# A change to a kernel

A Trainium2 kernel in raw Bass. Each change is traced through the code before it is run; then its result is given, and at the end why.

## The inputs

From the reference program:

~~~python
D_MODEL = 1024
BATCH = 1
SEQ = 512
DEPTH = 2
HEAD_DIM = 64
ATTN_HQ = 8
ATTN_HKV = 2
ATTN_GROUP = ATTN_HQ // ATTN_HKV
WINDOW = 128
ATTN_BLOCK = 128
ROT_DIM = HEAD_DIM // 4
ROPE_THETA = 500000.0
DN_H = 4
DN_DK = 64
DN_DV = 64
DN_CONV = 4
DN_CHUNK = 64
CV_GROUPS = 4
CV_C = CV_GROUPS * HEAD_DIM
CV_K = 31
ATTN_QW = ATTN_HQ * HEAD_DIM
ATTN_KVW = ATTN_HKV * HEAD_DIM
DN_KW = DN_H * DN_DK
DN_VW = DN_H * DN_DV
D_MIX = ATTN_QW + DN_VW + CV_C
IN_SIZES = (ATTN_QW, ATTN_KVW, ATTN_KVW, DN_KW, DN_KW, DN_VW, DN_H, DN_H, DN_VW, 2 * CV_C)
N_IN = ATTN_QW + 2 * ATTN_KVW + 2 * DN_KW + 2 * DN_VW + 2 * DN_H + 2 * CV_C
D_FF = 2816
N_EXPERTS = 8
TOP_K = 2
D_FF_EXPERT = 1024
N_DENSE = (DEPTH + 1) // 2
N_MOE = DEPTH // 2
EPS = 1e-6
kernel_name = 'hymba_style_swa_deltanet_conformer_moe_adaln'
~~~

The reference program's inputs, by name, type and shape:

~~~text
x: float32 [1, 512, 1024]
c: float32 [1, 1024]
positions: int32 [1, 512]
ada_w: float32 [2, 2, 1024, 3072]
ada_b: float32 [2, 2, 3072]
norm_mix_g: float32 [2, 1024]
norm_ffn_g: float32 [2, 1024]
w_in: float32 [2, 1024, 2312]
attn_sinks: float32 [2, 8]
dn_conv_w: float32 [2, 4, 768]
dn_a_log: float32 [2, 4]
dn_dt_bias: float32 [2, 4]
dn_norm_g: float32 [2, 64]
cv_dw_w: float32 [2, 31, 256]
cv_dw_b: float32 [2, 256]
cv_ln_g: float32 [2, 256]
cv_ln_b: float32 [2, 256]
w_out: float32 [2, 1024, 1024]
ffn_w_gate: float32 [1, 1024, 2816]
ffn_w_up: float32 [1, 1024, 2816]
ffn_w_down: float32 [1, 2816, 1024]
router_w: float32 [1, 1024, 8]
router_b: float32 [1, 8]
moe_w_gate: float32 [1, 8, 1024, 1024]
moe_w_up: float32 [1, 8, 1024, 1024]
moe_w_down: float32 [1, 8, 1024, 1024]
final_norm_g: float32 [1024]
~~~

## The kernel

This version passes the check below. Parts that the changes do not touch are left out, as marked.

~~~python
import numpy as np
import concourse.bass as bass
from concourse import mybir
from contextlib import ExitStack
F32 = mybir.dt.float32
F32R = mybir.dt.float32r
I32 = mybir.dt.int32
ALU = mybir.AluOpType
ACT = mybir.ActivationFunctionType
AX = mybir.AxisListType
P = 128
D = 1024
S = 512
DC = D // P
DEPTH = 2
# ... lines 16 to 21 left out
CV_K = 31
D_FF = 2816
FC = D_FF // P
NE = 8
FE = 1024 // P
N_IN_TILES = 18
# ... lines 28 to 49 left out
T_IN = [0, 70 + 16]
T_OUT = [18, 70 + 16 + 18]
# ... lines 52 to 55 left out
NT = 24
NUN = NT // 2
RING = 12
PAIRS = NB * NT // 2
UNITS = [("g", 0, 0), ("g", 0, 4), ("u", 0, 0), ("u", 0, 4), ("g", 1, 0), ("g", 1, 4), ("u", 1, 0), ("u", 1, 4),
         ("d", 0, 0), ("d", 1, 0), ("d", 0, 4), ("d", 1, 4)]
KD = FC // 2
U_IN = [1, 1 + 9 + 4 + 22 + 4]
U_OUT = [1 + 9, U_IN[1] + 9]
# ... lines 65 to 68 left out
G_IN, G_GATE, G_FFN, G_END = 8, 12, 20, 48
ORDER = [DK, DK + 1, DQ, DQ + 1, DV, DV + 1, CB, CB + 1, CA, CA + 1, V0, K0, Q0, Q0 + 1, Q0 + 2, Q0 + 3, DZ, DZ + 1]
I_CB, I_CA, I_V, I_K, I_Q, I_DZ = 6, 8, 10, 11, 12, 16
# ... lines 72 to 146 left out
def trunk(nc, xT, consts, params, pos, ada, w8, w11, wm, outT):
    ctx = ExitStack()
    with ctx:
        def sb(name, shape, dt=F32, stack=ctx):
            return stack.enter_context(nc.sbuf_tensor(name, [P] + shape, dt))
        sems = {}
        def sem(name):
            if name not in sems:
                sems[name] = ctx.enter_context(nc.semaphore(name))
            return sems[name]
# ... lines 157 to 160 left out
            hhi = sb("hhi", [DC, S], F32R, stack=room)
# ... lines 162 to 164 left out
        hlo = sb("hlo", [DC, S], F32R)
        mod = sb("mod", [96])
# ... lines 167 to 170 left out
        rstd = sb("rstd", [S])
        cact = sb("cact", [DC])
        with ExitStack() as room:
            raw = sb("raw", [2, KD * P], stack=room)
            whi = sb("whi", [2, KD * P], F32R, stack=room)
            wlo = sb("wlo", [2, KD * P], F32R, stack=room)
# ... lines 177 to 230 left out
        adac = scr[:, 17 * 1024:18 * 1024].rearrange("p (j n) -> p j n", j=4)
        def adar(g):
            at = (5, 7, 9, 11, 19, 21, 23, 5)[g] if g < G_IN else 13 + 2 * (g % 2)
            return scr[:, at * 1024:(at + 2) * 1024]
        def ada_ring(g):
            return (0, 1, 2, 3, 6, 7, 8, 0)[g] if g < G_IN else g % 2
        def ada_landed(engine, g):
            if g < G_IN:
                engine.wait_ge(sem(f"landed{ada_ring(g)}"), 32 if g == 7 else 16)
            else:
                engine.wait_ge(sem(f"landed{ada_ring(g)}"), 16 * (2 - g % 2 + (g - G_IN) // 2) + 16)
# ... lines 242 to 245 left out
        ps = ctx.enter_context(nc.psum_tensor("ps", [P, 8, 512], F32))
        def C(name, rows=P):
            lo, hi = C_COLS[name]
            return cst[0:rows, lo:hi]
        def PR(name, n=0, w=1, rows=P):
            lo, _ = P_COLS[name]
            return par[0:rows, lo + n:lo + n + w]
# ... lines 253 to 264 left out
        def side(ap, n):
            return ap[:, n * S:(n + 1) * S]
# ... lines 267 to 271 left out
        ST = unit(11)[:, 0:7 * 128].rearrange("p (n a j) -> p n a j", n=7, a=2)
        EX = [side(unit(3 + a // 2), a % 2).rearrange("p (c k) -> p c k", c=2) for a in range(4)]
        PT = [side(unit(9 + a // 2), a % 2).rearrange("p (c k q) -> p c k q", c=2, k=2) for a in range(4)]
        OSQ, ORMS, YD = unit(5), unit(6), unit(12)
# ... lines 276 to 279 left out
        UT, CY, ZT = unit(22), unit(23), unit(24)
# ... lines 281 to 292 left out
        def tile_of(kind):
            if kind < K0:
                return QT[kind]
            return {K0: KT, V0: VT, CB: side(CY, 0), CB + 1: side(CY, 1), DZ: side(ZT, 0), DZ + 1: side(ZT, 1)}[kind]
        def conv_in(i):
            return VV[:, i - 4, :] if i >= 4 else QK[:, i // 2, i % 2, :]
        def by_pe(g):
# ... lines 300 to 306 stand in the diff
            def load_ada(g):
                if g == G_IN:
                    sp.wait_ge(sem("sincos"), 2)
                if g == 7:
                    sp.wait_ge(sem("ada_used"), 1)
                elif g >= G_IN + 2:
                    sp.wait_ge(sem("ada_acc"), summed(g - 2))
                sp.dma_start(adar(g), ada[g, :, :]).then_inc(sem(f"landed{ada_ring(g)}"), 16)
            def load_ada_half(g, half):
                if g == G_FFN:
                    sp.wait_ge(sem("ylo_ready"), 6)
                elif half == 0:
                    sp.wait_ge(sem("ada_hstep"), 7 * (g - 1 - G_FFN) + 4)
                else:
                    sp.wait_ge(sem("ada_acc"), summed(g - 1))
                sp.dma_start(adah[:, half, :], ada[g, :, half * 1024:half * 1024 + 1024])\
                    .then_inc(sem(f"landed{4 + half}"), 16)
            def load_tile(g):
                if g >= 2:
                    sp.wait_ge(sem("lo_ready"), g - 1)
                wide = T_DN0 <= g < T_DN0 + 16
                at = g if g < T_DN0 else g - 16
                for first in (T_IN[0], T_IN[1] - 16):
                    if first <= at < first + N_IN_TILES:
                        at = first + ORDER[at - first]
# ... lines 332 to 382 left out
            sp.wait_ge(sem("ylo_ready"), 6 * DEPTH)
# ... lines 384 to 456 left out
        def _(pe):
# ... lines 458 to 466 left out
                    ins.then_inc(sem("ada_used"), 1)
                    return
                pe.wait_ge(sem("ada_acc"), summed(g))
# ... lines 470 to 472 left out
                ins.then_inc(sem("ada_used"), 1)
            def square_sum(s, k):
                pe.wait_ge(sem("sq_ready"), 8 * s + k + 1)
                ins = pe.matmul(ps[:, 2, :], C("ones"), squares_of(s)[:, k, :], start=(k == 0), stop=(k == DC - 1))
                if k == DC - 1:
                    ins.then_inc(sem("ssum_ready"), 1)
# ... lines 479 to 486 left out
                    pe.wait_ge(sem("lo_ready"), g + 1)
# ... lines 488 to 496 left out
                    ins.then_inc(sem("tile_done"), 1)
            def first_pair(g, h_done):
                pe.wait_ge(sem("lo_ready"), g + 2)
# ... lines 500 to 508 left out
                            ins.then_inc(sem("tile_done"), 1)
            def tile(g, slot, b, rhs_hi, rhs_lo, k0, kn, start, stop, chunk=None):
                part(g, slot, b, rhs_hi, rhs_lo, k0, range(kn), True, True, chunk, start, stop)
            for layer in range(DEPTH):
# ... lines 513 to 629 left out
                def absorb():
                    pe.wait_ge(sem("uw_ready"), v)
                    for hd, m, cp, u, cr, pr in units():
                        at = hd // 2 * 8 + 4 * cp + m
# ... lines 634 to 636 left out
                def scan_step(n):
# ... lines 638 to 642 left out
                        pe.wait_ge(sem("state_ready"), 7 * layer + n)
# ... lines 644 to 658 left out
                    pe.wait_ge(sem("state_ready"), 7 * v)
# ... lines 660 to 675 left out
                                pe.wait_ge(sem("o_chunks"), 8 * layer + 2 * m + hp)
# ... lines 677 to 682 left out
                            of_chunk(hp, 0, 2 * m + 1).then_inc(sem("o_chunks"), 1)
                def output_sums():
                    pe.wait_ge(sem("o_read"), v)
# ... lines 686 to 688 left out
                def rotate(c):
                    pe.wait_ge(sem("tile_copied"), 6 * layer + (2 if c == 4 else c + 3))
                    pe.wait_ge(sem("vtok_ready"), v)
                    if c != 4:
                        pe.wait_ge(sem("roped"), 5 * layer + c + 1)
                    pe.matmul(ps[:, 6, :], C("rot"), KT if c == 4 else QT[c], start=True, stop=True)\
                        .then_inc(sem("rot_done"), 1)
# ... lines 696 to 701 left out
                middle = {2: [lambda: norm_sum(0)], 3: [lambda: norm_sum(1)], 4: [lambda: norm_sum(2), keys_in_tokens],
                          5: [lambda: norm_sum(3)], 6: [columns, lambda: exponents(0)], 7: [lambda: query_scale(1)],
                          14: [solve], 15: [absorb]}
                after = {5: [combine_rows], 6: [lambda: query_scale(0), lambda: exponents(1)], 7: [gram],
                         8: [lambda: values_in_tokens(0)]}
                for lv in range(1, 6):
                    middle.setdefault(I_INV + lv - 1, []).append(lambda lv=lv: inverse_x(lv))
# ... lines 709 to 721 stand in the diff
                        pe.wait_ge(sem("bank_free1"), U_IN[layer])
                        first_pair(T_IN[layer], 16 * layer)
                        gates_of_tokens()
                    elif t == 1:
                        pass
                    elif t in middle:
                        part(*args, range(0, 4), True, False)
                        for piece in middle[t]:
                            piece()
                        part(*args, range(4, 8), False, True)
                    else:
# ... lines 733 to 746 stand in the diff
                    ins.then_inc(sem("scores_done"), 1)
                def probs_turned(i):
# ... lines 749 to 756 left out
                    ins.then_inc(sem("pt_done"), 1)
                def attend(i):
# ... lines 759 to 765 stand in the diff
                        for kb in range(first, 2):
                            ins = pe.matmul(ps[:, 4, at:at + 64], PT[i % 4][:, c, kb, :],
                                            VTOK[:, n - 1 + kb, 64 * a:64 * a + 64], start=(kb == first), stop=(kb == 1))
                    ins.then_inc(sem("pv_done"), 1)
                def out_turned(n):
                    pe.wait_ge(sem("on_ready"), 4 * layer + n + 1)
                    if n:
                        pe.wait_ge(sem("ylo_ready"), LO_OF[layer][n - 1])
                    else:
                        pe.wait_ge(sem("state_ready"), 7 * v)
                    for c in range(4):
                        ins = pe.transpose(ps[:, 5, c * P:(c + 1) * P], ON[:, c * P:(c + 1) * P], C("ident"))
                    ins.then_inc(sem("ot_done"), 1)
                def conv_sum(src, waited, done):
                    pe.wait_ge(sem(waited), v)
# ... lines 781 to 828 stand in the diff
                if layer == 1:
                    summed_squares(3)
                else:
                    square_sum(s, DC - 1)
                if layer == 0:
                    for j in range(2):
                        pe.wait_ge(sem(f"bank_free{j}"), U_GU0)
                    first_pair(T_GU0, 8)
                    for i in range(1, FC):
                        for j in range(2):
                            pe.wait_ge(sem(f"bank_free{j}"), U_GU0 + i)
# ... lines 840 to 842 left out
                    for n in range(DC):
                        pe.wait_ge(sem(f"bank_free{n % 2}"), U_DN0 + n // 2)
# ... lines 845 to 849 left out
                            pe.wait_ge(sem("mod_ready"), 6)
# ... lines 851 to 853 left out
                else:
# ... lines 855 to 911 left out
                    pe.wait_ge(sem("mod_ready"), 8)
                    feature_row(mod[:, 88:96], 6)
                    for b in range(NB):
                        for t in range(NT):
                            what, half, k0 = UNITS[t // 2]
# ... lines 917 to 943 left out
                    def out_turned(c):
                        pe.wait_ge(sem("final_norm"), c + 1)
                        for k in range(DC):
                            ins = pe.transpose(ps[:, 2 * c + k // 4, (k % 4) * P:(k % 4) * P + P],
                                               yg[:, c, 1, k * P:(k + 1) * P], C("ident"))
                        ins.then_inc(sem("out_turned"), 1)
# ... lines 950 to 959 left out
        def _(act):
            count = {}
            def mark(ins, name, n=1):
                count[name] = count.get(name, 0) + n
                ins.then_inc(sem(name), 1)
                act.wait_ge(sem(name), count[name])
            def split(g):
                slot = g % 2
                width = KD * P if T_DN0 <= g < T_DN0 + 16 else DC * P
                act.wait_ge(sem(f"tile_in{slot}"), 16 * (g // 2) + 16)
                if g >= 2:
                    act.wait_ge(sem("tile_done"), g - 1)
                act.activation(whi[:, slot, 0:width], raw[:, slot, 0:width], ACT.Copy).then_inc(sem("hi_ready"), 1)
            def square(s, k):
                act.activation(squares_of(s)[:, k, :], x[:, k, :], ACT.Square).then_inc(sem("sq_ready"), 1)
# ... lines 975 to 988 left out
            def residual_done(first, n):
                act.wait_ge(sem(f"bank_free{n % 2}"), first + n // 2 + 1)
# ... lines 991 to 1004 left out
            act.wait_ge(sem("mod_ready"), 2)
            def high(q):
# ... lines 1007 to 1013 left out
            for layer in range(DEPTH):
                v = layer + 1
                shifted(2 * layer)
                def free(t):
                    return sem(f"bank_free{t % 2}")
# ... lines 1019 to 1028 left out
                    act.activation(LN8, ps[0:8, 6, :], ACT.Ln, bias=C("eps", 8)).then_inc(sem("ln_ready"), 1)
# ... lines 1030 to 1039 left out
                def decays(kind, out):
                    act.wait_ge(sem("spread_done"), 2 * layer + kind + 1)
                    for u in range(NU):
                        ins = act.activation(cmp(out)[:, u, :], two(2 + 2 * kind)[:, u, :], ACT.Exp,
                                             bias=colb[:, u % 4, u // 4:u // 4 + 1])
# ... lines 1045 to 1048 left out
                def values_scaled(par):
                    act.wait_ge(sem("vtok_done"), 2 * layer + par + 1)
                    for u in range(8 * par, 8 * par + 8):
                        ins = act.activation(VBKBG[:, u, 0:64], ps[:, 6, u % 8 * 64:u % 8 * 64 + 64], ACT.Copy,
                                             scale=cole[:, u % 4, 2, u // 4:u // 4 + 1])
                    ins.then_inc(sem("vb_ready"), 1)
                def x_out(lv):
# ... lines 1056 to 1060 left out
                    act.activation(cmp(XX), two(2), ACT.Copy).then_inc(sem("xs_ready"), 1)
                def solved():
                    act.wait_ge(sem("uw_done"), v)
                    act.activation(UW, four_banks(), ACT.Copy).then_inc(sem("uw_ready"), 1)
                def values_by_token():
                    act.wait_ge(sem("vt_done"), v)
                    act.activation(VTOK, ps[:, 6, :].rearrange("p (n d) -> p n d", n=4), ACT.Copy)\
                        .then_inc(sem("vtok_ready"), 1)
                def absorbed():
# ... lines 1070 to 1081 stand in the diff
                        x_out(t - I_INV + 1)
                        if t == 9:
                            values_scaled(1)
# ... lines 1085 to 1108 left out
                        act.wait_ge(sem("tile_done"), T_IN[layer] + t + 1)
# ... lines 1110 to 1121 left out
                def exps(i):
                    p, at = i // 4 % 2, i // 2 % 2 * 4 + i % 2 * 2
                    lo = P if i < 4 else 0
                    act.wait_ge(sem("mx_ready"), STEPS * layer + i + 1)
                    for c in range(2):
                        ins = act.activation(EX[i % 4][:, c, lo:256], EX[i % 4][:, c, lo:256], ACT.Exp,
                                             bias=negm[p][:, at + c:at + c + 1], accum_out=rsum[p][:, at + c:at + c + 1])
# ... lines 1129 to 1131 left out
                def turned(i):
# ... lines 1133 to 1136 left out
                    act.activation(PT[i % 4][:, :, lo:2, :],
                                   ps[:, 2 + i % 2, :].rearrange("p (c k q) -> p c k q", c=2, k=2)[:, :, lo:2, :],
                                   ACT.Copy).then_inc(sem("pt_ready"), 1)
                def attended(n):
                    act.wait_ge(sem("ot_done"), 4 * layer + n + 1)
# ... lines 1142 to 1190 stand in the diff
                rms(s)
                if layer == 0:
                    act.wait_ge(sem("mod_ready"), 5)
# ... lines 1194 to 1197 left out
                if layer == 0:
                    for i in range(FC):
                        split(T_GU0 + 2 * i + 2)
                        act.wait_ge(sem("tile_done"), T_GU0 + 2 * i + 1)
                        act.wait_ge(sem("bank_free1"), U_GU0 + i)
                        act.activation(sg[:], ps[:, 0, :], ACT.Silu).then_inc(sem("bank_free0"), 1)
                        split(T_GU0 + 2 * i + 3)
                        act.wait_ge(sem("bank_free1"), U_GU0 + i + 1)
                        act.activation(ghi[:, i:i + 1, :], gt[:].unsqueeze(1), ACT.Copy).then_inc(sem("ghi_ready"), 1)
# ... lines 1207 to 1216 left out
                    act.wait_ge(sem("mod_ready"), 8)
# ... lines 1218 to 1274 left out
                        act.wait_ge(sem("out_turned"), c + 1)
# ... lines 1276 to 1296 left out
        def _(dve):
            count = {}
            here = [0]
            def link(ins):
                here[0] += 1
                ins.then_inc(sem("dve_step"), 1)
                dve.wait_ge(sem("dve_step"), here[0])
            def mark(ins, name):
                count[name] = count.get(name, 0) + 1
                ins.then_inc(sem(name), 1)
                dve.wait_ge(sem(name), count[name])
            def tt(out, a, b, op=ALU.mult):
                return dve.tensor_tensor(out, a, b, op)
            def stt(out, a, s, b, op0=ALU.mult, op1=ALU.add):
                return dve.scalar_tensor_tensor(out=out, in0=a, scalar=s, in1=b, op0=op0, op1=op1)
            def split(g):
                slot = g % 2
                width = KD * P if T_DN0 <= g < T_DN0 + 16 else DC * P
                dve.wait_ge(sem("hi_ready"), g + 1)
                dve.tensor_tensor(wlo[:, slot, 0:width], raw[:, slot, 0:width], whi[:, slot, 0:width].bitcast(F32),
                                  ALU.subtract).then_inc(sem("lo_ready"), 1)
# ... lines 1318 to 1331 left out
            def modulation(lo, hi, s0=0, s1=0):
                mark(tt(mod[:, lo:hi], ps[:, 7, lo:hi], PR("adab", lo, hi - lo), ALU.add), "mod_ready")
                if s1 > s0:
                    mark(stt(sclg[:, s0:s1, :], mod[:].rearrange("p (s t k) -> p s t k", s=4, t=3)[:, s0:s1, 1, :], 1.0,
                             PR("ng", DC * s0, DC * (s1 - s0)).rearrange("p (s k) -> p s k", s=s1 - s0), ALU.add, ALU.mult),
                         "mod_ready")
            def square_added(s, k):
                dve.wait_ge(sem("sq_ready"), 8 * s + k + 1)
                if k > 1:
                    dve.wait_ge(sem("sq_added"), 6 * (s - 2) + k - 1)
                sq = squares_of(s)
# ... lines 1343 to 1349 stand in the diff
                    ada_landed(dve, g)
                for k in range(DC):
                    for g in gs:
                        j = g % 4
                        w = adar(g)[:, k * 256:(k + 1) * 256]
                        if k == 0:
                            ins = ada_first(g, w)
                        else:
# ... lines 1358 to 1363 stand in the diff
                for k in range(4 * half, 4 * half + 4):
                    w = adah[:, half, (k - 4 * half) * 256:(k - 4 * half) * 256 + 256]
                    if k == 0:
                        dve.wait_ge(sem("ada_used"), g - 1)
# ... lines 1368 to 1371 left out
                    ins.then_inc(sem("ada_acc") if k == DC - 1 else sem("ada_hstep"), 1)
# ... lines 1373 to 1383 left out
            dve.wait_ge(sem("ada_used"), G_IN)
# ... lines 1385 to 1393 left out
            for layer in range(DEPTH):
# ... lines 1395 to 1412 left out
                    dve.wait_ge(sem("tile_done"), T_IN[layer] + t + 1)
                    o, src = conv_in(t), ps[:, t % 2, :]
                    if t == 0 and layer == 0:
                        dve.wait_ge(sem("ada_used"), G_IN)
# ... lines 1417 to 1462 left out
                    dve.wait_ge(sem("tile_done"), T_IN[layer] + t + 1)
# ... lines 1464 to 1466 left out
                def roped(c):
                    q = KT if c == 4 else QT[c]
                    at = 5 * layer + (1 if c == 4 else c + 2)
                    dve.wait_ge(sem("rot_done"), at)
                    link(tt(ROTT, ps[:, 6, :], sinb[:]))
                    link(tt(q, q, cosb[:]))
                    mark(tt(q, q, ROTT, ALU.add), "roped")
# ... lines 1474 to 1477 left out
                def taps(m):
                    for _ in range(min(m, len(tap_list))):
# ... lines 1480 to 1484 left out
                        else:
                            dve.wait_ge(sem(f"tap{n}"), CV_K * layer + d)
                            ins = stt(o[:, d:], src[:, :S - d], w, o[:, d:])
                        ins.then_inc(sem(f"tap{n}"), 1)
                def state(n):
# ... lines 1490 to 1496 stand in the diff
                        mark(ins, "state_ready")
                def queries_less_absorbed():
                    dve.wait_ge(sem("wk_done"), v)
                    dve.wait_ge(sem("np_ready"), v)
                    for hp in range(2):
                        q = side(QG, hp).rearrange("p (m c j) -> p c m j", m=4, c=2)
# ... lines 1503 to 1509 stand in the diff
                    if t >= 13:
                        roped((4, 0, 1, 2, 3)[t - 13])
                    if t < 6:
                        short_conv(t)
                    if I_INV <= t < I_INV + 5:
# ... lines 1515 to 1522 stand in the diff
                        rows_end()
                    if t == 7:
# ... lines 1525 to 1534 left out
                    if layer == 0 and t in (6, 9):
                        ada_groups((G_IN + (2 if t == 6 else 3),))
                    if 10 <= t < 15:
                        taps((3, 3, 3, 4, 6)[t - 10])
                    if t == 15:
# ... lines 1540 to 1555 stand in the diff
                    ex = EX[i % 4][:, :, lo:256]
                    dve.wait_ge(sem("scores_done"), STEPS * layer + i + 1)
# ... lines 1558 to 1567 left out
                def normed(n):
# ... lines 1569 to 1579 left out
                def attended(n):
                    dve.wait_ge(sem("yhi_ready"), LO_OF[layer][n])
                    tt(hlo[:, 0:4, n * P:(n + 1) * P], ps[:, 5, :].rearrange("p (c q) -> p c q", c=4),
# ... lines 1583 to 1646 stand in the diff
                inverse(s)
                scaled(s)
# ... lines 1649 to 1651 left out
                if layer == 0:
                    dve.wait_ge(sem("xs_cleared"), 16 * NB)
                    for i in range(FC):
# ... lines 1655 to 1657 left out
                        dve.wait_ge(sem("tile_done"), T_GU0 + 2 * i + 2)
                        dve.wait_ge(sem("bank_free0"), U_GU0 + i + 1)
                        dve.wait_ge(sem("glo_ready"), i + 1)
                        tt(gt[:], ps[:, 1, :], sg[:]).then_inc(sem("bank_free1"), 1)
                        dve.wait_ge(sem("ghi_ready"), i + 1)
                        tt(glo[:, i, :], gt[:], ghi[:, i, :].bitcast(F32), ALU.subtract).then_inc(sem("glo_ready"), 1)
# ... lines 1664 to 1666 left out
                            dve.wait_ge(sem("ada_used"), G_FFN + FC)
# ... lines 1668 to 1675 left out
                    dve.wait_ge(sem("ada_used"), G_END)
                    modulation(2 * G_FFN + 8, 2 * G_END, 2, 4)
                else:
# ... lines 1679 to 1791 left out
                    def normed(c):
                        dve.wait_ge(sem("rms_ready"), 4 + c + 1)
                        dve.wait_ge(sem("htok_ready"), 8)
                        link(dve.reciprocal(rt[:, 88 + c:89 + c], rt[:, 84 + c:85 + c]))
                        stt(yg[:, c, 1, :], yg[:, c, 0, :], rt[:, 88 + c:89 + c], frow[:, 1, :], ALU.mult, ALU.mult)\
                            .then_inc(sem("final_norm"), 1)
# ... lines 1798 to 1805 left out
def _tiles(w):
    k, n = w.shape
    return w.reshape(k // P, P, n // P, P).transpose(2, 1, 0, 3).reshape(n // P, P, k)
def kernel(**inputs):
# ... lines 1810 to 1812 left out
    q_cols = np.concatenate([np.r_[c * 64:c * 64 + 64, (c + 4) * 64:(c + 4) * 64 + 64] for c in range(4)])
    db0 = 512 + 256 + 768
    in_cols = np.concatenate([q_cols, np.arange(512, db0), np.arange(db0 + 8, 2312)])
    out_rows = np.concatenate([q_cols, np.arange(512, 1024)])
# ... lines 1817 to 1823 stand in the diff
    tiles.append(np.zeros((2, P, D), np.float32))
    w8 = np.concatenate(tiles)
    which = {"g": a["moe_w_gate"][0], "u": a["moe_w_up"][0], "d": a["moe_w_down"][0]}
    wm = np.stack([which[m][:, k * P:(k + 4) * P, f * S:(f + 1) * S].reshape(NE, 4, P, S).transpose(0, 2, 1, 3)
# ... lines 1828 to 1845 left out
    put("dng", np.tile(a["dn_norm_g"].T, (2, 1)))
# ... lines 1847 to 1863 left out
~~~

## The check

Each version is built for the chip and then run in the instruction-level simulator with its race detector on. The run must end, and the outputs must be finite and agree with the reference within bounds. A version can fail by a data race, a semaphore race, a deadlock, NaN or inf, wrong values, a read of memory that it has not written, or a refusal by the build. The simulator fills memory that was never written with NaN and refuses most reads of bytes that still belong to an earlier tile.

## Change 1, to the kernel above

~~~diff
--- before.py
+++ after.py
@@ -300,7 +300,10 @@
             return g in BY_PE
         def summed(g):
             return g + 1 - sum(p < g for p in BY_PE)
-        LO_OF = [[6 * layer + at for at in (1, 3, 5, 6)] for layer in range(DEPTH)]
+        LO_OF = [[6 * layer + at for at in (1, 2, 3, 4)] for layer in range(DEPTH)]
+        I_FILL = I_DZ
+        FILL_BANK = (4, 6)
+        OUT_BANK = (0, 1, 3, 4, 0, 1, 0, 1)
         block = ctx.enter_context(nc.Block())
         @block.sync
         def _(sp):
@@ -709,13 +712,9 @@
                     after.setdefault(I_INV + lv - 1, []).append(lambda lv=lv: inverse_y(lv))
                 middle[9].append(lambda: values_in_tokens(1))
                 middle[11].append(values_turned)
-                for c in range(5):
+                for c in range(4):
                     after.setdefault(12 + c, []).append(lambda c=c: rotate((4, 0, 1, 2, 3)[c]))
-                middle[16] = [lambda: scan_step(0)]
-                after[16].insert(0, lambda: scan_step(1))
-                middle[17] = [lambda: scan_step(2)]
-                after[17] = [lambda: scan_step(3)]
-                for t in range(N_IN_TILES):
+                for t in range(I_FILL):
                     pe.wait_ge(sem(f"bank_free{t % 2}"), U_IN[layer] + t // 2)
                     args = (T_IN[layer] + t, t % 2, t % 2, hhi, hlo, 0)
                     if t == 0:
@@ -733,14 +732,14 @@
                         part(*args, range(DC), True, True)
                     for piece in after.get(t, []):
                         piece()
-                pe.wait_ge(sem("roped"), 5 * v)
                 def scores(i):
                     n, r, b = i // 4, slice(64 * (i // 2 % 2), 64 * (i // 2 % 2) + 64), i % 2
                     lo = P if n == 0 else 0
                     if i >= 2:
                         pe.wait_ge(sem("mx_ready"), STEPS * layer + i - 1)
                     else:
-                        pe.wait_ge(sem(f"bank_free{b}"), U_IN[layer] + 9)
+                        pe.wait_ge(sem("roped"), 5 * layer + 3 + 2 * b)
+                        pe.wait_ge(sem(f"bank_free{b}"), U_IN[layer] + 8)
                     for c in range(2):
                         ins = pe.matmul(ps[:, b, c * 256 + lo:c * 256 + 256], QT[2 * b + c][r, n * P:(n + 1) * P],
                                         KT[r, (n - 1) * P + lo:(n + 1) * P], start=True, stop=True)
@@ -759,7 +758,9 @@
                     n, a, b = i // 4, i // 2 % 2, i % 2
                     first = 1 if n == 0 else 0
                     pe.wait_ge(sem("pt_ready"), STEPS * layer + i + 1)
-                    if i % 4 == 0 and n:
+                    if i == 0:
+                        pe.wait_ge(sem("bank_free0"), U_IN[layer] + 9)
+                    elif i % 4 == 0:
                         pe.wait_ge(sem("on_ready"), 4 * layer + n)
                     for c in range(2):
                         at = (2 * b + c) * P + a * 64
@@ -781,48 +782,85 @@
                     for n in range(2):
                         ins = pe.matmul(ps[:, 6, :], C("ones"), side(src, n), start=(n == 0), stop=(n == 1))
                     ins.then_inc(sem(done), 1)
+                def gate_tile(js):
+                    for j in js:
+                        t, k = I_FILL + j // DC, j % DC
+                        if k == 0:
+                            pe.wait_ge(sem("lo_ready"), T_IN[layer] + t + 1)
+                        w_hi = whi[:, t % 2, k * P:(k + 1) * P]
+                        w_lo = wlo[:, t % 2, k * P:(k + 1) * P]
+                        o = ps[:, FILL_BANK[j // DC], :]
+                        pe.matmul(o, w_hi, hhi[:, k, :], start=(k == 0), stop=False)
+                        pe.matmul(o, w_hi, hlo[:, k, :], start=False, stop=False)
+                        ins = pe.matmul(o, w_lo, hhi[:, k, :], start=False, stop=(k == DC - 1))
+                        if k == DC - 1:
+                            ins.then_inc(sem("tile_done"), 1)
+                if layer == 0:
+                    for g in range(G_IN, G_GATE):
+                        ada_sum(g)
+                scan_step(0)
+                gate_tile(range(0, 3))
+                rotate(3)
+                gate_tile(range(3, 5))
                 scores(0)
+                gate_tile(range(5, 6))
                 scores(1)
+                gate_tile(range(6, 8))
+                pieces = {0: (8, 10), 1: (10, 12), 2: (12, 13), 3: (13, 14), 4: (14, 15), 5: (15, 16)}
                 for i in range(STEPS):
                     if i + 2 < STEPS:
                         scores(i + 2)
                     probs_turned(i)
                     if i:
                         attend(i - 1)
-                    if i in (0, 2, 4):
-                        scan_step(4 + i // 2)
-                    if i == 1:
-                        conv_sum(CY, "taps_done", "cmean_done")
-                    if i == 3:
-                        conv_sum(UT, "csq_ready", "cvar_done")
-                    if i % 4 == 1 and i > 4:
-                        out_turned(i // 4 - 1)
-                    if i == 6:
-                        pe.wait_ge(sem("crms_ready"), v)
+                    if i < 6:
+                        scan_step(i + 1)
+                        gate_tile(range(*pieces[i]))
+                    if i == 7:
+                        pe.wait_ge(sem("bank_free1"), U_IN[layer] + 9)
                         outputs()
                     if i == 9:
                         output_sums()
+                    if i == 11:
+                        pe.wait_ge(sem("osq_ready"), 2 * v)
+                        conv_sum(CY, "taps_done", "csum_done")
+                    if i % 4 == 1 and i > 4:
+                        out_turned(i // 4 - 1)
                 attend(STEPS - 1)
-                if layer == 0:
-                    pe.wait_ge(sem("crms_ready"), 1)
-                    for g in range(G_IN, G_GATE):
-                        ada_sum(g)
+                conv_sum(UT, "csq_ready", "csum_done")
                 s = 2 * layer + 1
-                pe.wait_ge(sem("ylo_ready"), 6 * v - 1)
-                part(T_OUT[layer], 0, 0, hhi, hlo, 0, range(4, 8), True, False)
+                def out_half(w, n, high):
+                    if n % 2 == 0:
+                        pe.wait_ge(sem("lo_ready"), T_OUT[layer] + w + 1)
+                    for k in range(4):
+                        at = n % 2 * 4 * P + k * P
+                        w_hi, w_lo = whi[:, w % 2, at:at + P], wlo[:, w % 2, at:at + P]
+                        o, r = ps[:, OUT_BANK[n], :], (4 if high else 0) + k
+                        pe.matmul(o, w_hi, hhi[:, r, :], start=(not high and k == 0), stop=False)
+                        pe.matmul(o, w_hi, hlo[:, r, :], start=False, stop=False)
+                        ins = pe.matmul(o, w_lo, hhi[:, r, :], start=False, stop=(high and k == 3))
+                    if n % 2:
+                        ins.then_inc(sem("tile_done"), 1)
+                    elif high:
+                        ins.then_inc(sem("out_half"), 1)
                 out_turned(3)
-                part(T_OUT[layer] + 1, 1, 1, hhi, hlo, 0, range(4, 8), True, False)
+                pe.wait_ge(sem("ylo_ready"), 6 * v - 2)
+                for w in range(2):
+                    out_half(w, 2 * w, False)
+                    out_half(w, 2 * w + 1, False)
                 pe.wait_ge(sem("ylo_ready"), 6 * v)
-                for n in range(DC):
-                    if n < 2:
-                        part(T_OUT[layer] + n, n, n, hhi, hlo, 0, range(4), False, True)
+                squares_due = {3: (0,), 4: (1, 2), 5: (3, 4), 6: (5,), 7: (6,)}
+                for w in range(2, DC):
+                    if w < 4:
+                        out_half(w, 2 * w - 4, True)
+                        out_half(w, 2 * w - 3, True)
                     else:
-                        pe.wait_ge(sem(f"bank_free{n % 2}"), U_OUT[layer] + n // 2)
-                        tile(T_OUT[layer] + n, n % 2, n % 2, hhi, hlo, 0, DC, True, True)
-                    if n and layer == 0:
-                        square_sum(s, n - 1)
-                    if layer == 0 and n >= 2:
-                        ada_sum(G_GATE + n - 2)
+                        pe.wait_ge(sem(f"bank_free{w % 2}"), U_OUT[layer] + w // 2)
+                        tile(T_OUT[layer] + w, w % 2, w % 2, hhi, hlo, 0, DC, True, True)
+                    if layer == 0:
+                        for k in squares_due.get(w, ()):
+                            square_sum(s, k)
+                        ada_sum(G_GATE + w - 2)
                 if layer == 0:
                     ada_sum(G_FFN - 2)
                     ada_sum(G_FFN - 1)
@@ -1070,12 +1108,13 @@
                     act.wait_ge(sem("wk_done"), v)
                     act.activation(cmp(NP), four_banks()[:, :, 0:64], ACT.Copy, scale=-1.0).then_inc(sem("np_ready"), 1)
                 def copied(t):
-                    act.activation(tile_of(ORDER[t]), ps[:, t % 2, :], ACT.Silu if t >= I_DZ else ACT.Copy)\
+                    bank = t % 2 if t < I_FILL else FILL_BANK[t - I_FILL]
+                    act.activation(tile_of(ORDER[t]), ps[:, bank, :], ACT.Copy)\
                         .then_inc(free(t), 1)
                     if I_V <= t < I_DZ:
                         act.wait_ge(free(t), U_IN[layer] + t // 2 + 1)
                         act.sem_inc(sem("tile_copied"), 1)
-                for t in range(N_IN_TILES):
+                for t in range(I_FILL):
                     if I_INV <= t < I_INV + 5:
                         if t == 9:
                             values_scaled(0)
@@ -1142,49 +1181,59 @@
                     act.activation(hhi[:, 0:4, n * P:(n + 1) * P], ps[:, 5, :].rearrange("p (c q) -> p c q", c=4), ACT.Copy)\
                         .then_inc(sem("yhi_ready"), 1)
                 exps(0)
+                act.wait_ge(sem("tile_done"), T_IN[layer] + I_FILL + 1)
+                copied(I_FILL)
                 for i in range(STEPS):
                     if i + 1 < STEPS:
                         exps(i + 1)
                     turned(i)
-                    if i == 2:
-                        act.wait_ge(sem("cxc_ready"), v)
-                        act.activation(UT, CY, ACT.Square).then_inc(sem("csq_ready"), 1)
-                    if i == 4:
-                        act.wait_ge(sem("cvar_done"), v)
-                        mark(act.activation(rstd[:], ps[:, 6, :], ACT.Ln, scale=1.0 / 256, bias=C("eps")), "act_step")
-                        act.activation(rstd[:], rstd[:], ACT.Exp, scale=-0.5).then_inc(sem("crms_ready"), 1)
+                    if i == 3:
+                        split(T_OUT[layer])
+                    if i == 5:
+                        act.wait_ge(sem("tile_done"), T_IN[layer] + I_FILL + 2)
+                        copied(I_FILL + 1)
                     if i in (6, 10, 14):
                         attended(i // 4 - 1)
                     if i == 7:
-                        act.wait_ge(sem("cn_ready"), v)
-                        for n in range(2):
-                            ins = act.activation(side(CY, n), side(CY, n), ACT.Silu,
-                                                 scale=PR("lng", layer * 2 + n), bias=PR("lnb", layer * 2 + n))
-                        mark(ins, "act_step")
-                        act.activation(hhi[:, 6:8, :], CY.rearrange("p (a s) -> p a s", a=2), ACT.Copy)\
-                            .then_inc(sem("yhi_ready"), 1)
-                    if i == 8:
                         act.wait_ge(sem("o_chunks"), 8 * v)
                         act.activation(OSQ, ps[:, 6:8, :].rearrange("p b n -> p (b n)"), ACT.Square)\
                             .then_inc(sem("osq_ready"), 1)
+                    if i == 8:
+                        split(T_OUT[layer] + 1)
                     if i == 10:
                         act.wait_ge(sem("oss_done"), v)
-                        mark(act.activation(ORMS, ps[:, 6:8, :].rearrange("p b n -> p (b n)"), ACT.Ln, scale=1.0 / 64,
-                                            bias=C("eps")), "act_step")
-                        act.activation(ORMS, ORMS, ACT.Exp, scale=-0.5).then_inc(sem("orms_ready"), 1)
-                    if i == 12:
-                        act.wait_ge(sem("yd_ready"), v)
-                        act.activation(hhi[:, 4:6, :], YD.rearrange("p (a s) -> p a s", a=2), ACT.Copy)\
-                            .then_inc(sem("yhi_ready"), 1)
+                        act.activation(ORMS, ps[:, 6:8, :].rearrange("p b n -> p (b n)"), ACT.Copy)\
+                            .then_inc(sem("osq_ready"), 1)
+                    if i == 13:
+                        act.wait_ge(sem("cxc_ready"), v)
+                        act.activation(UT, CY, ACT.Square).then_inc(sem("csq_ready"), 1)
+                act.wait_ge(sem("osq_ready"), 2 * v)
+                mark(act.activation(ORMS, ORMS, ACT.Ln, scale=1.0 / 64, bias=C("eps")), "act_step")
+                act.wait_ge(sem("csum_done"), 2 * v)
+                mark(act.activation(rstd[:], ps[:, 6, :], ACT.Ln, scale=1.0 / 256, bias=C("eps")), "act_step")
                 attended(3)
+                act.activation(rstd[:], rstd[:], ACT.Exp, scale=-0.5).then_inc(sem("crms_ready"), 1)
+                act.activation(ORMS, ORMS, ACT.Exp, scale=-0.5).then_inc(sem("orms_ready"), 1)
+                for j in range(2):
+                    act.wait_ge(free(j), U_IN[layer] + 9)
+                act.activation(ZT, ZT, ACT.Silu).then_inc(sem("orms_ready"), 1)
+                act.wait_ge(sem("cn_ready"), v)
+                for n in range(2):
+                    ins = act.activation(side(CY, n), side(CY, n), ACT.Silu,
+                                         scale=PR("lng", layer * 2 + n), bias=PR("lnb", layer * 2 + n))
+                mark(ins, "act_step")
+                act.activation(hhi[:, 6:8, :], CY.rearrange("p (a s) -> p a s", a=2), ACT.Copy).then_inc(sem("yhi_ready"), 1)
+                act.wait_ge(sem("yd_ready"), v)
+                act.activation(hhi[:, 4:6, :], YD.rearrange("p (a s) -> p a s", a=2), ACT.Copy).then_inc(sem("yhi_ready"), 1)
                 if layer == 0:
                     gate_weights(1)
                 s = 2 * layer + 1
-                for n in range(DC):
-                    if n:
-                        residual_done(U_OUT[layer], n - 1)
-                        square(s, n - 1)
-                    split(T_OUT[layer] + n + 2)
+                squares_due = {3: (0, 1), 4: (2, 3), 5: (4,), 6: (5,), 7: (6,)}
+                for w in range(DC):
+                    for n in squares_due.get(w, ()):
+                        residual_done(U_OUT[layer], n)
+                        square(s, n)
+                    split(T_OUT[layer] + w + 2)
                 table_for_roots()
                 residual_done(U_OUT[layer], DC - 1)
                 square(s, DC - 1)
@@ -1343,7 +1392,7 @@
                 tt(sq[:, k, :], sq[:, k, :], sq[:, k - 1, :], ALU.add).then_inc(sem("sq_added"), 1)
             def ada_first(g, w):
                 if g >= 4:
-                    dve.wait_ge(sem("ada_used"), {4: 1, 6: 2, 7: 5}.get(g, G_IN))
+                    dve.wait_ge(sem("ada_used"), {4: 1, 6: 2, 7: 5}.get(g, max(G_IN, g - 3)))
                 return dve.tensor_scalar(adac[:, g % 4, :], w, cact[:, 0:1], None, ALU.mult)
             def ada_groups(gs):
                 for g in gs:
@@ -1358,6 +1407,17 @@
                             dve.wait_ge(sem("ada_step"), 7 * (summed(g) - 1) + k)
                             ins = stt(adac[:, j, :], w, cact[:, k:k + 1], adac[:, j, :])
                         ins.then_inc(sem("ada_acc") if k == DC - 1 else sem("ada_step"), 1)
+            def ada_part(g, k0, ks):
+                if k0 == 0:
+                    ada_landed(dve, g)
+                for k in range(k0, k0 + ks):
+                    w = adar(g)[:, k * 256:(k + 1) * 256]
+                    if k == 0:
+                        ins = ada_first(g, w)
+                    else:
+                        dve.wait_ge(sem("ada_step"), 7 * (summed(g) - 1) + k)
+                        ins = stt(adac[:, g % 4, :], w, cact[:, k:k + 1], adac[:, g % 4, :])
+                    ins.then_inc(sem("ada_acc") if k == DC - 1 else sem("ada_step"), 1)
             def ada_half(g, half):
                 n = g - G_FFN
                 dve.wait_ge(sem(f"landed{4 + half}"), 16 * n + 16)
@@ -1490,7 +1550,8 @@
                     dve.wait_ge(sem("scan_done"), 7 * layer + n + 1)
                     new = ps[:, 5:8:2, 256 + n % 2 * 64:320 + n % 2 * 64]
                     if n == 0:
-                        mark(dve.tensor_copy(ST[:, 0], new), "state_ready")
+                        dve.tensor_copy(ST[:, 0, 0, :], new[:, 0, :])
+                        mark(dve.tensor_copy(ST[:, 0, 1, :], new[:, 1, :]), "state_ready")
                     else:
                         for hp in range(2):
                             ins = stt(ST[:, n, hp, :], ST[:, n - 1, hp, :], egl[:, hp * 8 + n:hp * 8 + n + 1], new[:, hp, :])
@@ -1503,7 +1564,7 @@
                         ins = tt(q, q, ps[:, 2 + 2 * hp:4 + 2 * hp, :]
                                  .rearrange("p c (m j) -> p c m j", j=P)[:, :, :, 64:128], ALU.subtract)
                     ins.then_inc(sem("r_ready"), 1)
-                for t in range(N_IN_TILES):
+                for t in range(I_FILL):
                     if t == 7:
                         query_scaled(0)
                         query_scaled(1)
@@ -1515,8 +1576,7 @@
                         level(t - I_INV + 1)
                     if t == 6:
                         keys_scaled()
-                    if t < 16:
-                        split(T_IN[layer] + t + 2)
+                    split(T_IN[layer] + t + 2)
                     if t == 1:
                         rows_begin()
                     if t == 3:
@@ -1540,16 +1600,6 @@
                         taps(2)
                         queries_less_absorbed()
                         taps(3)
-                    if t == 16:
-                        state(0)
-                        taps(3)
-                        state(1)
-                        split(T_IN[layer] + 18)
-                    if t == 17:
-                        state(2)
-                        taps(3)
-                        split(T_IN[layer] + 19)
-                        state(3)
                 def maxima(i):
                     n, p, b, at = i // 4, i // 4 % 2, i % 2, i // 2 % 2 * 4 + i % 2 * 2
                     lo = P if n == 0 else 0
@@ -1583,64 +1633,80 @@
                        hhi[:, 0:4, n * P:(n + 1) * P].bitcast(F32), ALU.subtract).then_inc(sem("ylo_ready"), 1)
                 cy = CY.rearrange("p (a s) -> p a s", a=2)
                 link(dve.tensor_scalar(nsink, PR("sink", layer * 8, 8), -1.0, None, ALU.mult))
+                roped(2)
+                if layer == 0:
+                    dve.wait_ge(sem("ada_used"), G_GATE)
+                    modulation(2 * G_IN, 2 * G_GATE)
+                state(0)
+                roped(3)
                 for i in range(STEPS):
                     maxima(i)
-                    if i < 2:
-                        taps(6 if i == 0 else 2 * CV_K)
-                    if i == 1:
+                    if 2 <= i < 8:
+                        state(i - 1)
+                    if i in (6, 10, 14):
+                        normed(i // 4 - 1)
+                    if i in (8, 12):
+                        attended(i // 4 - 2)
+                    if i < 6:
+                        taps(2)
+                    if i == 6:
+                        taps(2 * CV_K)
                         for n in range(2):
                             dve.wait_ge(sem(f"tap{n}"), CV_K * v)
                         dve.sem_inc(sem("taps_done"), 1)
-                    if i in (2, 4, 6):
-                        state(3 + i // 2)
-                    if i == 3:
-                        dve.wait_ge(sem("cmean_done"), v)
+                    if i == 7:
+                        split(T_OUT[layer])
+                    if i == 8:
+                        dve.wait_ge(sem("o_chunks"), 8 * v)
+                        dve.wait_ge(sem("osq_ready"), 2 * layer + 1)
+                        mark(dve.tensor_scalar(YD, ps[:, 6:8, :].rearrange("p b n -> p (b n)"), PR("dng", layer), None, ALU.mult),
+                             "o_read")
+                    if i == 9:
+                        split(T_OUT[layer] + 1)
+                    if i == 12:
+                        dve.wait_ge(sem("csum_done"), 2 * layer + 1)
                         mark(stt(cy, ps[:, 6:7, :].broadcast_to([P, 2, S]), -1.0 / 256, cy), "cxc_ready")
-                    if i in (6, 10, 14):
-                        normed(i // 4 - 1)
-                    if i == 7:
-                        dve.wait_ge(sem("crms_ready"), v)
-                        dve.wait_ge(sem("csq_ready"), v)
-                        tt(cy, cy, rstd[:].unsqueeze(1).broadcast_to([P, 2, S])).then_inc(sem("cn_ready"), 1)
-                    if i in (8, 12):
-                        attended(i // 4 - 2)
-                    if i == 9:
-                        dve.wait_ge(sem("yhi_ready"), 6 * layer + 2)
-                        tt(hlo[:, 6:8, :], cy, hhi[:, 6:8, :].bitcast(F32), ALU.subtract).then_inc(sem("ylo_ready"), 1)
-                        dve.wait_ge(sem("o_chunks"), 8 * v)
-                        for j in range(2):
-                            dve.wait_ge(sem(f"bank_free{j}"), U_IN[layer] + 9)
-                        dve.wait_ge(sem("osq_ready"), v)
-                        mark(stt(YD, ps[:, 6:8, :].rearrange("p b n -> p (b n)"), PR("dng", layer), ZT, ALU.mult, ALU.mult),
-                             "o_read")
-                    if i == 13:
-                        dve.wait_ge(sem("orms_ready"), v)
-                        tt(YD, YD, ORMS).then_inc(sem("yd_ready"), 1)
-                    if i == 15:
-                        dve.wait_ge(sem("yhi_ready"), 6 * layer + 4)
-                        tt(hlo[:, 4:6, :], YD.rearrange("p (a s) -> p a s", a=2), hhi[:, 4:6, :].bitcast(F32), ALU.subtract)\
-                            .then_inc(sem("ylo_ready"), 1)
+                    if layer == 0 and i in (11, 13, 14, 15):
+                        ada_part(G_GATE, (11, 13, 14, 15).index(i) * 2, 2)
                 attended(2)
                 normed(3)
                 attended(3)
+                dve.wait_ge(sem("crms_ready"), v)
+                dve.wait_ge(sem("csq_ready"), v)
+                tt(cy, cy, rstd[:].unsqueeze(1).broadcast_to([P, 2, S])).then_inc(sem("cn_ready"), 1)
+                dve.wait_ge(sem("orms_ready"), 2 * layer + 1)
+                link(tt(YD, YD, ORMS))
+                dve.wait_ge(sem("orms_ready"), 2 * v)
+                tt(YD, YD, ZT).then_inc(sem("yd_ready"), 1)
+                dve.wait_ge(sem("yhi_ready"), 6 * layer + 5)
+                tt(hlo[:, 6:8, :], cy, hhi[:, 6:8, :].bitcast(F32), ALU.subtract).then_inc(sem("ylo_ready"), 1)
+                dve.wait_ge(sem("yhi_ready"), 6 * layer + 6)
+                tt(hlo[:, 4:6, :], YD.rearrange("p (a s) -> p a s", a=2), hhi[:, 4:6, :].bitcast(F32), ALU.subtract)\
+                    .then_inc(sem("ylo_ready"), 1)
                 if layer == 0:
                     gate_weights(1)
-                def residual(n, j, done, gate, uses):
-                    dve.wait_ge(sem("tile_done"), done)
+                def residual(n, j, done, gate, uses, bank=None):
+                    bank = j if bank is None else bank
+                    if done:
+                        dve.wait_ge(sem("tile_done"), done)
                     dve.wait_ge(sem(f"bank_free{j}"), uses)
-                    stt(x[:, bass.ds(n, 1), :], ps[:, j:j + 1, :], mod[:, bass.ds(n + gate, 1)], x[:, bass.ds(n, 1), :])\
+                    stt(x[:, bass.ds(n, 1), :], ps[:, bank:bank + 1, :], mod[:, bass.ds(n + gate, 1)], x[:, bass.ds(n, 1), :])\
                         .then_inc(sem(f"bank_free{j}"), 1)
-                if layer == 0:
-                    dve.wait_ge(sem("ada_used"), G_GATE)
-                    modulation(2 * G_IN, 2 * G_GATE)
                 s = 2 * layer + 1
-                for n in range(DC):
-                    residual(n, n % 2, T_OUT[layer] + n + 1, layer * 48 + 16, U_OUT[layer] + n // 2)
-                    split(T_OUT[layer] + n + 2)
-                    if layer == 0:
-                        ada_groups((G_GATE + n,))
-                    elif 1 <= n < DC - 1:
-                        square_added(3, n)
+                chunks_due = {2: (0, 1), 3: (2, 3), 4: (4,), 5: (5,), 6: (6,), 7: (7,)}
+                added_due = {4: (1,), 5: (2, 3), 6: (4, 5), 7: (6,)}
+                for w in range(DC):
+                    for n in chunks_due.get(w, ()):
+                        done = {0: 0, 1: 3, 2: 0, 3: 4}.get(n, n + 1)
+                        if not done:
+                            dve.wait_ge(sem("out_half"), 2 * layer + n // 2 + 1)
+                        residual(n, n % 2, done and T_OUT[layer] + done, layer * 48 + 16, U_OUT[layer] + n // 2, OUT_BANK[n])
+                    split(T_OUT[layer] + w + 2)
+                    if layer == 0 and w:
+                        ada_groups((G_GATE + w,))
+                    if layer == 1:
+                        for k in added_due.get(w, ()):
+                            square_added(3, k)
                 if layer == 0:
                     dve.wait_ge(sem("ada_used"), G_FFN)
                     modulation(2 * G_GATE, 2 * G_FFN, 1, 2)
@@ -1817,7 +1883,9 @@
     tiles = []
     for layer in range(DEPTH):
         tiles.append(_tiles(a["w_in"][layer][:, in_cols]))
-        tiles.append(_tiles(a["w_out"][layer][out_rows]))
+        o = _tiles(a["w_out"][layer][out_rows])
+        halves = [np.concatenate([o[n][:, at:at + D // 2], o[n + 1][:, at:at + D // 2]], 1) for at in (0, D // 2) for n in (0, 2)]
+        tiles.append(np.concatenate([np.stack(halves), o[4:]]))
         if layer == 0:
             g, u = _tiles(a["ffn_w_gate"][0]), _tiles(a["ffn_w_up"][0])
             tiles.append(np.stack([g, u], 1).reshape(-1, P, D))
~~~

### Trace

1. Hunks in order.
- `LO_OF` becomes (1,2,3,4); `I_FILL`=16, `FILL_BANK`=(4,6), `OUT_BANK`.
- PE: the tile loop stops at 16; `rotate(3)` and all scan steps move out; `scores(0/1)` waits change; `attend(0)` waits on `bank_free0`.
- PE: `gate_tile` (banks 4, 6), early `ada_sum(8..11)` (bank 7), a new attention schedule, and `out_half` (banks 0, 1, 3, 4, semaphore `out_half`).
- ACT: gate tiles are copied without Silu, Silu on `ZT` comes later, `ORMS` is staged, `orms_ready` and `osq_ready` count two per layer, squares are rescheduled.
- DVE: `ada_first` bound, `ada_part`, `state(0)` as two copies, new loop positions, `residual` gets a bank.
- Host: the first four `w_out` tiles are repacked by halves.

2. Gate tiles. PE waits `lo_ready` T_IN+17 and T_IN+18. The DVE loop splits t+2 up to T_IN+17 at t=15, so both are supplied. `gate_tile(range(6, 8))` closes tile 16 before the attention loop, and pieces 8..15 close tile 17 at i=5. `tile_done` reaches T_IN+17, then T_IN+18, the values ACT awaits. The slots agree with `t % 2`, since both T_IN values are even.

3. Is bank 4 free before j=0? `queries_less_absorbed` reads banks 2 to 5. `scan_step(0)` comes first and writes bank 5, which that same read covers. Its waits are among lines left out; the old order needed the same protection for bank 5. After the tile, `attend(0)` waits `bank_free0` >= U_IN+9, which only `copied(16)` completes. Closed on the printed side.

4. Is bank 6 free before j=8? `rotate(3)` writes it and `roped(3)` reads it. `scores(1)` waits `roped` >= 5*layer+5, the fifth mark, before j=8 is issued. `outputs()` then waits `bank_free1` >= U_IN+9, from `copied(17)`. Closed. `scores(0)` waits 5*layer+3, that is K, Q0, Q1, and reads QT[0], QT[1]. Closed.

5. State chain. For i from 1, `scan_step(i+1)` at PE trip i needs `state(i)`, run by DVE at trip i+1 after `maxima(i+1)`, whose scores went out at PE trip i-1; `state(0)` runs before the loop. At i=5: `attend(4)` needs `normed(0)`, DVE trip 6, which needs `attend(3)` from PE trip 4 and `state(5)` from `scan_step(5)`, also trip 4. `out_turned(0)` needs state 7, DVE trip 7, after `maxima(7)`; `scores(7)` was already issued at PE trip 5. No cycle.
The two copies of `state(0)` read bank 5 and bank 7 separately, so neither spans bank 6 while `rotate(3)` writes it. The mark is on the second; VectorE is strict FIFO, and the old loop form also signals after its last op.

6. `hhi` is overwritten by ACT `attended(0)`; does PE still read it? At PE trip 5, `gate_tile(range(15, 16))` precedes `out_turned(0)`, and ACT waits `ot_done`. The TensorE matmuls complete in program order (the Trainium skill, "TensorE: Matmul & The Clock Gate"). Closed.

7. Banks 6 and 7 later. PE trip 7 gives `o_chunks`; ACT squares to `OSQ`; DVE waits `osq_ready` 2*layer+1, reads, marks `o_read`; `output_sums` at trip 9; ACT copies at trip 10 (`osq_ready` 2v). PE trip 11 waits 2v, then `conv_sum(CY)`. DVE trip 12 takes csum 2*layer+1; ACT trip 13 squares to `UT`; PE sums again after the loop. Each overwrite follows the last reader. In layer 1 the targets are 3, 4 for both semaphores.

8. Tail. ACT needs csum 2v before `attended(3)`; PE issues that sum before `out_turned(3)`. `yhi_ready`: four attended, then conv (5), then delta (6), matching the DVE waits and `LO_OF`. `YD*ORMS` is linked before `YD*ZT`; Silu waits both bank counters and signals 2v. The product of norm, gate and `dng` is unchanged. Closed.

9. `w_out` halves. Host tile order: (o0,o1) k 0..3, (o2,o3) k 0..3, (o0,o1) k 4..7, (o2,o3) k 4..7, then o4 on. `out_half(0, 0/1, False)` reads r=0..3, columns `n % 2 * 512`; w=2,3 read r=4..7. They match. The low part waits `ylo_ready` 6v-2, all four attention chunks; the high part waits 6v. Bank 3 was released through `pt_ready` 16, bank 4 through `on_ready` in `out_turned(3)`, and banks 0/1 through the maxima that precede the last exps.

10. Residuals. n=0 waits `out_half` 2*layer+1, n=1 tile_done T_OUT+3, n=2 `out_half` 2*layer+2, n=3 T_OUT+4. Tile w=4 waits `bank_free0` U_OUT+2, after chunks 0 and 2. w=7 waits U_OUT+3, after chunk 5. Splits: DVE w=0 supplies T_OUT+2, needing tile_done T_OUT+1 from the low half. Squares at ACT w=3 need chunks 0,1 from DVE w=2; PE asks for square 0 at w=3 and square 6 at w=7. Layer 1 additions 1..6 are all present. No cycle.

11. Ada. g=12 uses adac slot 0, last held by g=8; the wait is max(8,9)=9, so sum 8 is done. g=16 waits 13, sum 12, issued at PE w=2 while DVE is at w=4. `ada_part` covers k=0..7 with the same step formula. Does its landing come in time? The DMA order is left out: `load_ada(12)` must not sit behind `load_tile(T_OUT+4)`, which waits for a later split. `load_ada(12)` itself needs only the group-10 accumulation from t=6. Open on unseen lines.

12. Bank 7. `modulation(2 * G_IN, 2 * G_GATE)` reads columns 16..24 after `ada_used` 12, while PE may go straight to `scan_step(0)`, whose `new` is at columns 256..319. The bytes are disjoint, so the values are safe. Is it a bank conflict? The Trainium skill's page "PSUM — Partial Sum Buffer" says a TensorE write and a VectorE read in one bank and quadrant collide even at different columns. The printed waits do not order these two; other waits inside `scan_step` are left out. `new` alternates columns by `n % 2`, which would be pointless if every scan write waited for the previous read; that hints that same-bank overlap at other columns already occurs in the passing code. Later scan steps follow `state(0)`, which follows the modulation. This remains the one real exposure.

13. Weighing. Counts, halves, banks and schedules agree on every printed path. The riskiest access is the modulation read of bank 7 beside `scan_step(0)`: bytes are disjoint, and only a check by bank would object. Next is the hidden DMA order for ada group 12, a possible deadlock. `gate_tile` in bank 6, the riskiest new write, is closed by `pe.wait_ge(sem("roped"), 5 * layer + 3 + 2 * b)`. The forecast is a pass, with a data race as the main alternative.

Verdict before the run: it passes the check (chance of passing: 70 in 100).

### Result

The version failed with a data race.

~~~text
PsumBankConflict: PSUM bank conflict (core 0): DVE READ(ps) and the earlier PE WRITE(ps) both use PSUM bank 7, partitions 0-31, and nothing orders them: the earlier instruction is PE instruction #1011 and engine DVE is only synchronized with PE instructions through #1008.
Prior Instruction I-3373 :  PE Matmult out=[dt.float32@ps_set+3840:[[4096, 64], [1, 64]]] in=[dt.float32@scr_set+512:[[26624, 64], [1, 64]], dt.float32@scr_set+7680:[[26624, 64], [1, 64]]] start_tensor_calc=True stop_tensor_calc=True tile_size=(64, 64) tile_position=(0, 0) 
Current Instruction I-13187 : DVE TensorTensor wait:S[ada_used]>=12 out=[dt.float32@mod_set+16:[[96, 128], [1, 8]]] in=[dt.float32@ps_set+3600:[[4096, 128], [1, 8]], dt.float32@par_set+16:[[550, 128], [1, 8]]] op=AluOpType.add  update:S[mod_ready]++1
~~~

## Trying a fix

Step 12 named this exposure: `modulation(2 * G_IN, 2 * G_GATE)` reads `ps_set+3600` after `ada_used` 12, while PE #1011 writes `ps_set+3840` in `scan_step(0)`. DVE knows PE only through #1008. Waiting on `mod_ready` 3 before that scan step supplies the missing read-before-write order.

~~~diff
--- before.py
+++ after.py
@@ -799,4 +799,5 @@
                     for g in range(G_IN, G_GATE):
                         ada_sum(g)
+                    pe.wait_ge(sem("mod_ready"), 3)
                 scan_step(0)
                 gate_tile(range(0, 3))
~~~

The wait orders the bank 7 read before every scan write. The count is likely two initial marks plus this one, which agrees with the later waits for 5, 6 and 8. DVE reaches the modulation with `rotate(2)` and the four ada sums already issued, so no cycle appears. Remaining risks are the hidden load order for ada group 12 and another bank conflict that the first stop concealed. Chance of passing: 77 in 100.

The patched version passed the check.

The run confirms that the wait for `mod_ready` 3 orders the read before layer 0's first scan write and brings no deadlock; the patched version was not run on a chip. This is a cure. It gives up the overlap of `modulation(2 * G_IN, 2 * G_GATE)` with `scan_step(0)` and the tensor work behind it. The forecast guessed at two initial marks in left-out lines; the printed waits for 2 and 5 agree with that.

## Why change 1 failed

The rule is the one on the skill page that step 12 cites: PSUM is guarded by bank and quadrant, not by address.

Before the change, the modulation followed attention, so `state(6)` had already waited for the last scan step. The next sums into the bank waited on `pe.wait_ge(sem("ada_acc"), summed(g))`, which the vector engine fed after the modulation.

A chip could be harmed too, if the two accesses overlap in time.

The trace in hindsight. Step 12 found the exact pair and quoted the right bank rule, then let it go: "that hints that same-bank overlap at other columns already occurs in the passing code". This was inferred from the alternating columns `n % 2` and never checked. The kernel above passed the same check, which by its message compares bank and partitions, so the passing code was no evidence for such an overlap. The printed `pe.wait_ge(sem("state_ready"), 7 * layer + n)` also speaks against it, because it makes scan step n wait for the read by `state(n-1)`; the lines before it in `scan_step` are left out. Step 5 had already relied on that order. For n = 0 in layer 0 the target would be 0, so that line could hold nothing back.

The vector side could be judged from printed lines as well: between its `ada_used` wait and the modulation there is no wait on `scan_done`.

Step 13 says "only a check by bank would object", which contradicts the page cited in step 12, where the chip itself raises the error at disjoint columns. Step 12's own "The bytes are disjoint, so the values are safe" fails by the same page, since a colliding reader mostly gets wrong data. The second fault it named, a deadlock over ada group 12, is not in the patched version: that version keeps the same order of loads and ends its run.

To carry over. When one engine's access to PSUM comes to stand next to another engine's work, list every access of the other engine to the same bank and quadrant that no wait covers, and require an order for each, even at disjoint columns.
